# A change to a kernel

A Trainium2 kernel in Tile for eight cores. Each change is traced through the code before it is run; then its result is given, and at the end why.

## The inputs

From the reference program:

~~~python
D_MODEL = 1024
BATCH = 1
SEQ = 512
DEPTH = 1
HEAD_DIM = 64
NSA_HEADS = 8
NSA_KV_GROUPS = 2
NSA_HPG = NSA_HEADS // NSA_KV_GROUPS
CMP_BLOCK = 32
CMP_STRIDE = 16
CMP_HIDDEN = 256
SEL_BLOCK = 64
SEL_TOPK = 16
NSA_WINDOW = 512
Q_BLOCK = 128
FORCE_SCORE = 1e6
DIL_GROUPS = ((128, 1), (512, 4), (2048, 16))
DIL_HPG = 4
DIL_HEADS = DIL_HPG * len(DIL_GROUPS)
DIL_BLOCK = 128
D_FF = -(-8 * D_MODEL // (3 * 256)) * 256
NSA_Q = NSA_HEADS * HEAD_DIM
NSA_KV = 3 * 2 * NSA_KV_GROUPS * HEAD_DIM
NSA_GATE = NSA_HEADS * 3
DIL_QKV = 3 * DIL_HEADS * HEAD_DIM
MERGE_GATE = 2 * D_MODEL
IN_SPLITS = tuple(int(c) for c in np.cumsum([NSA_Q, NSA_KV, NSA_GATE, DIL_QKV]))
D_IN = NSA_Q + NSA_KV + NSA_GATE + DIL_QKV + MERGE_GATE
NSA_OUT = NSA_HEADS * HEAD_DIM
DIL_OUT = DIL_HPG * HEAD_DIM
N_ALIBI = NSA_HEADS + DIL_HEADS
EPS = 1e-6
NEG_INF = -1e30
TINY = 1e-30
kernel_name = "hybrid_nsa_dilated_alibi_trunk"
_drawn_inputs = setup_float32
def setup_float32(seed: int = 0) -> dict:
    key = jax.random.key(0)
    ks = jax.random.split(key, 16)
    def nrm(k, shape, fan):
        return jax.random.normal(k, shape, jnp.float32) * (fan ** -0.5)
    def gain(k, shape):
        return 1.0 + 0.01 * jax.random.normal(k, shape, jnp.float32)
    return {
        "x": jax.random.normal(ks[0], (BATCH, SEQ, D_MODEL), jnp.float32),
        "norm_mix": gain(ks[1], (DEPTH, D_MODEL)),
        "w_in": nrm(ks[2], (DEPTH, D_MODEL, D_IN), D_MODEL),
        "pe_k": 0.1 * jax.random.normal(ks[3], (DEPTH, CMP_BLOCK, HEAD_DIM), jnp.float32),
        "pe_v": 0.1 * jax.random.normal(ks[4], (DEPTH, CMP_BLOCK, HEAD_DIM), jnp.float32),
        "w_ck1": nrm(ks[5], (DEPTH, CMP_BLOCK * HEAD_DIM, CMP_HIDDEN), CMP_BLOCK * HEAD_DIM),
        "w_ck2": nrm(ks[6], (DEPTH, CMP_HIDDEN, HEAD_DIM), CMP_HIDDEN),
        "w_cv1": nrm(ks[7], (DEPTH, CMP_BLOCK * HEAD_DIM, CMP_HIDDEN), CMP_BLOCK * HEAD_DIM),
        "w_cv2": nrm(ks[8], (DEPTH, CMP_HIDDEN, HEAD_DIM), CMP_HIDDEN),
        "w_up_nsa": nrm(ks[9], (DEPTH, NSA_OUT, D_MODEL), NSA_OUT),
        "w_up_dil": nrm(ks[10], (DEPTH, DIL_OUT, D_MODEL), DIL_OUT),
        "w_out": nrm(ks[11], (DEPTH, D_MODEL, D_MODEL), D_MODEL),
        "norm_ffn": gain(ks[12], (DEPTH, D_MODEL)),
        "w_ffn_in": nrm(ks[13], (DEPTH, D_MODEL, 2 * D_FF), D_MODEL),
        "w_ffn_out": nrm(ks[14], (DEPTH, D_FF, D_MODEL), D_FF),
        "norm_final": gain(ks[15], (D_MODEL,)),
    }
def setup_float32(seed=0):
    import zlib
    import numpy as np
    out = dict(_drawn_inputs(seed))
    spreads = {}
    factors = {'norm_mix': 8.0, 'pe_k': 8.0, 'pe_v': 10.514, 'norm_ffn': 33.077, 'norm_final': 32.717}
    for name, (base, spread) in spreads.items():
        noise = np.random.default_rng([zlib.crc32(name.encode()), seed]).standard_normal(out[name].shape)
        drawn = base * np.exp(spread * noise) if base else spread * noise
        out[name] = __import__('jax').numpy.asarray(drawn.astype(out[name].dtype))
    for name, factor in factors.items():
        out[name] = (out[name] * factor).astype(out[name].dtype)
    return out
def setup_inputs():
    return {k: jnp.asarray(v).astype(jnp.bfloat16) for k, v in setup_float32(0).items()}
~~~

## The kernel

This version passes the check below. Parts that the changes do not touch are left out, as marked.

~~~python
import numpy as np
import ml_dtypes
from concourse import mybir
import concourse.bass as bass
from concourse.libnrt import PhysicalAddress, get_dma_mask_from_physical, logical_to_physical_core_id
from concourse.kernels.custom_comms.operand import DstId, remote_transfer
BF = mybir.dt.bfloat16
F16 = mybir.dt.float16
F32 = mybir.dt.float32
ALU = mybir.AluOpType
ACTF = mybir.ActivationFunctionType
AX = mybir.AxisListType
NEG = -1e30
NULL = -1e29
GROUPS = [list(range(8))]
Q, K0, KC, Q0, Q1, Q2, K1, K2, KS, KW = 0, 512, 1024, 1056, 1312, 1568, 1824, 2080, 2336, 2848
QKW, AUGW = 2336, 3360
def input_shard_spec():
    return {}
def _hilo(v):
    hi = v.astype(np.float16)
    lo = (v - hi.astype(np.float64)).astype(np.float16)
    return hi, lo
def _tables():
# ... lines 25 to 29 left out
    def qa(c, off, slope, tt):
        hi, lo = _hilo(-slope * tt)
        aug[c, 0, off:off + len(tt)] = 1
        aug[c, 1, off:off + len(tt)] = 1
        aug[c, 2, off:off + len(tt)] = hi
        aug[c, 3, off:off + len(tt)] = lo
    def ka(c, off, slope, tt):
        hi, lo = _hilo(slope * tt)
        aug[c, 0, off:off + len(tt)] = hi
        aug[c, 1, off:off + len(tt)] = lo
        aug[c, 2, off:off + len(tt)] = 1
        aug[c, 3, off:off + len(tt)] = 1
    posc = np.arange(32) * 16 + 31
    for c in range(8):
        hh, h = c // 2, c % 2
        own = (4 * np.arange(128)[None] + h + 2 * np.arange(2)[:, None]).reshape(-1)
        qa(c, Q, nsa[c], t)
        ka(c, KS, nsa[c], t)
# ... lines 48 to 54 left out
        ka(c, K2, d[2][hh], own)
    m = lambda ok: np.where(ok, 0.0, NEG)
    p = np.arange(128)
    dj = p[:, None] - p[None, :]
    tri = m(dj >= 0)
    tri4 = m((dj >= 0) & (dj % 4 == 0))
    cmN = np.zeros((128, 4, 32))
    for a in range(4):
        cmN[:, a, :] = m((a * 128 + p)[:, None] >= posc[None, :])
    cmN[:, :, 31] = NULL
    cmT = cmN.transpose(2, 1, 0).reshape(32, 512).astype(bf)
    masks = np.concatenate([tri, tri4, tri.T, tri4.T, cmN.reshape(128, 128)], 1).astype(bf)
    dm = np.zeros((2, 128, 514 + 128))
    win = lambda d_: m((d_ >= 0) & (d_ <= 128))
    for h in range(2):
        dm[h, :, 0:514] = win(4 * p[:, None] + h + 2 - np.arange(514)[None, :])
        for r in range(2):
            dm[h, :, 514 + r * 64:578 + r * 64] = win((4 * np.arange(64) + h + 2 * r)[None, :] - p[:, None])
    pair = ((p[:, None] % 64) == (p[None, :] % 64)).astype(np.float32)
    sel = np.zeros((8, 128, 2), np.float32)
    for c in range(8):
        sel[c, :, c % 2] = 1.0
    return (aug.reshape(32, AUGW), masks, dm.astype(bf).reshape(256, -1), pair,
            sel.reshape(1024, 2), np.concatenate([np.eye(128), -np.eye(128)], 1).astype(bf), cmT)
def _p2p(tc, cc, sem, plan):
    for arm in tc.SwitchCoreId([mybir.EngineType.Pool], n=256):
        base = arm.logical - arm.logical % 8
        items = plan(arm.logical % 8)
        per = 16 // len(items)
        taken, sends = 0, []
        for d, dst, src in items:
            pd = logical_to_physical_core_id(base + d, arm.node_id_4, trn_type="TRN2")
            free = get_dma_mask_from_physical(arm.pa.phys, pd) & ~taken
            mask = sum(1 << e for e in [e for e in range(16) if free >> e & 1][:per])
            taken |= mask
            pa = PhysicalAddress.from_phys(pd, node_id=arm.node_id_4)
            sends.append(remote_transfer(dst_ids=[DstId(rid=pa.rid, pnc=pa.pnc)], dma_engine_mask=mask,
                                         remote_sem=sem.sem, src=src, dst=dst))
        cc.remote_dma_fused(sends)
def kernel(tc, ins, outs):
    with tc.manual_schedule():
        _body(tc, ins, outs)
def _body(tc, ins, outs):
    nc = tc.nc
    out = outs[0]
    aug_t, masks_t, dm_t, pair_t, sel_t, id_t, cmT_t = [
        nc.inline_tensor(a, name=f"tb{i}") for i, a in enumerate(_tables())]
    w_in = ins["w_in"][0]
    V, A, P, T, SY = nc.vector, nc.scalar, nc.gpsimd, nc.tensor, nc.sync
    with tc.sbuf_pool(name="sb", bufs=1) as sb, tc.psum_pool(name="ps", bufs=7) as pp:
        cnt = [0]
        def bank(shape, dt=F32):
            cnt[0] += 1
            return pp.tile(shape, dt, name=f"bk{cnt[0]}", tag="bk", bufs=7)
        def st(shape, dt, name, tag=None):
            return sb.tile(shape, dt, name=name, tag=tag or name)
        def mm(o, l, r, s, e):
            T.matmul(o, l, r, start=s, stop=e, skip_group_check=True)
        issued = []
        def ld(dst, src, win=None):
            d = SY.dma_start(out=dst, in_=src)
            issued.append(d.ins)
            if win:
                tc.add_manual_dep(d.ins, issued[-1 - win].name,
                                  mybir.DependencyInfo(mybir.DependencyClass.Sync, mybir.DependencyReason.DATA),
                                  reason="bounded prefetch")
        xt = st([128, 4, 1024], BF, "xt")
        gl = st([16, 128], BF, "gl")
        idb = st([128, 256], BF, "idb")
# ... lines 124 to 129 left out
        pid = SY.partition_id()
# ... lines 131 to 133 left out
        dlv = w_in[:, 1304:3608].rearrange("(k p) (b c) -> p k b c", p=128, c=256)
        def ldw(dst, off, n, win=None):
            ld(dst, w_in[:, bass.ds(off, n)].rearrange("(k p) c -> p k c", p=128), win)
        wA = st([128, 8, 128], BF, "wA")
        wV = st([128, 8, 99], BF, "wV")
        wD = st([128, 8, 6, 64], BF, "wD")
        wD2 = st([128, 8, 2, 64], BF, "wD2")
        wM = st([128, 8, 256], BF, "wM")
        ldw(wA[:, :, 0:64], goff + (mem + mem // 3) * 128, 64)
        ldw(wA[:, :, 64:128], pid * 64, 64)
        ldw(wV[:, :, 0:32], goff + 384 + (mem // 2) * 256 + (mem % 2) * 32, 32)
        ld(wV[:, :, 32:96], dlv[:, :, 6, bass.ds(hoff, 64)])
        ldw(wV[:, :, 96:99], 1280 + pid * 3, 3)
        for b, jj in enumerate((0, 1, 2, 4, 3, 5)):
            ld(wD[:, :, b, :], dlv[:, :, jj, bass.ds(hoff, 64)])
        for b in range(2):
            ld(wD2[:, :, b, :], dlv[:, :, 7 + b, bass.ds(hoff, 64)])
        QK = st([68, QKW], F16, "QK")
        KG = st([68, 2, 512], F16, "KG")
        ld(QK[64:68, :], aug_t[bass.ds(pid * 4, 4), 0:QKW])
        ld(KG[64:68, :, :], aug_t[bass.ds(pid * 4, 4), QKW:AUGW].rearrange("p (b c) -> p b c", b=2))
        dmt = st([128, 642], BF, "dmt")
        ld(dmt[:], dm_t[bass.ds((pid % 2) * 128, 128), :])
        mk = st([128, 384 + 640], BF, "mk")
        ld(mk[:, 384:], masks_t[:])
        wide, dmask, triT, tri4T = mk[:, 0:512], mk[:, 384:640], mk[:, 640:768], mk[:, 768:896]
        ident, nident, cmN = idb[:, 0:128], idb[:, 128:256], mk[:, 896:1024]
        pel = st([8, 128], BF, "pel")
        ld(pel[:, 0:64], ins["pe_k"][0, bass.ds(mem * 8, 8), :])
        ld(pel[:, 64:128], ins["pe_v"][0, bass.ds(mem * 8, 8), :])
        tokm = st([128, 64], F32, "tokm")
        ld(tokm[:], pair_t[:, 0:64])
        selt = st([128, 2], F32, "selt")
        ld(selt[:], sel_t[bass.ds(pid * 128, 128), :])
        ldw(wM[:], 3608 + pid * 256, 256)
        wc = st([128, 8, 256], BF, "wc")
        for i, nm in enumerate(("w_ck1", "w_cv1")):
            ld(wc[i * 64:(i + 1) * 64, :, :],
               ins[nm][0][bass.ds(mem * 512, 512), :].rearrange("(l d) c -> d l c", d=64))
        cmTt = st([32, 512], BF, "cmTt")
        ld(cmTt[:], cmT_t[:])
        cmT = cmTt[:]
        wc2 = st([128, 2, 2, 64], BF, "wc2")
        for i, nm in enumerate(("w_ck2", "w_cv2")):
            ld(wc2[:, i, :, :], ins[nm][0].rearrange("(k p) c -> p k c", p=128))
        W = 3
        wup = st([128, 8, 1024], BF, "wup")
        for q in range(4):
            ld(wup[0:64, 2 * q:2 * q + 2, :], ins["w_up_nsa"][0][q * 128:(q + 1) * 128, :].rearrange("(r p) c -> p r c", p=64), W)
        for q in range(2):
            ld(wup[64:128, 2 * q:2 * q + 2, :], ins["w_up_dil"][0][q * 128:(q + 1) * 128, :].rearrange("(r p) c -> p r c", p=64), W)
        xo = st([128, 512], BF, "xo")
        for hf in range(2):
            ld(xo[hf * 64:(hf + 1) * 64, :], ins["x"][0, bass.ds(pid * 64, 64), hf * 512:(hf + 1) * 512])
        pairm = st([128, 128], F32, "pairm")
        ld(pairm[:], pair_t[:])
        wo = st([128, 8, 1024], BF, "wo")
        for j in range(8):
            ld(wo[:, j, :], ins["w_out"][0][j * 128:(j + 1) * 128, :], W)
        wg = st([128, 8, 2, 352], BF, "wg")
        fv = ins["w_ffn_in"][0].rearrange("(k p) (b c) -> p k b c", p=128, c=2816)
        for q in range(2):
            for b in range(2):
                ld(wg[:, q * 4:q * 4 + 4, b, :], fv[:, q * 4:q * 4 + 4, b, bass.ds(pid * 352, 352)], W)
        wf = st([128, 3, 1024], BF, "wf")
        g3 = st([128, 512], BF, "g3")
        def late_loads(after):
            for kt, n in enumerate((128, 128, 96)):
                ld(wf[0:n, kt, :], ins["w_ffn_out"][0][bass.ds(pid * 352 + kt * 128, n), :])
                tc.add_manual_dep(issued[-1], after.name,
                                  mybir.DependencyInfo(mybir.DependencyClass.Sync, mybir.DependencyReason.DATA),
                                  reason="exchange first")
            for hf in range(2):
                ld(g3[hf * 64:(hf + 1) * 64, :], ins["norm_final"][hf * 512:(hf + 1) * 512].unsqueeze(0).to_broadcast([64, 512]))
        warm = st([1, 2], F32, "warm")
        V.memset(warm[:], 0.0)
        A.activation(warm[:, 1:2], warm[:, 0:1], ACTF.Tanh)
        ones = st([128, 128], BF, "ones")
        V.memset(ones[:], 1.0)
        onesf = st([128, 128], F32, "onesf")
        V.memset(onesf[:], 1.0)
        mhalf = st([128, 1], F32, "mhalf")
        V.memset(mhalf[:], -0.5)
        V.memset(mk[:, 0:384], 0.0)
        vN = st([128, 4, 2, 65], BF, "vN")
# ... lines 219 to 227 left out
        CC = st([128, 528], F16, "CC")
# ... lines 229 to 231 left out
        pwarm = pp.tile([128, 384], F32, name="pwarm", tag="warm", bufs=1)
        def keep_busy(n):
            for _ in range(n):
                mm(pwarm[:], ones[:], mk[:, 0:384], True, True)
# ... lines 236 to 238 left out
        gT = st([128, 16], F32, "gT")
# ... lines 240 to 244 left out
        xs = st([128, 4, 1024], F16, "xs")
        hT = [st([128, 8, 128], F16, f"hT{a}") for a in range(4)]
        hO = st([128, 8, 2, 128], F16, "hO")
        junk = st([128, 1024], BF, "junk")
        junk2 = st([128, 1024], BF, "junk2")
# ... lines 250 to 252 left out
        def norm(a):
            V.tensor_scalar(xs[:, a, :], xt[:, a, :], rr[:, a:a + 1], None, ALU.mult)
            pts[a] = pt = bank([128, 8, 128], F16)
            for k in range(8):
                T.transpose(pt[:, k, :], xs[:, a, k * 128:(k + 1) * 128], id16[:])
        def evac(a, lo, hi):
            V.tensor_tensor(hT[a][:, lo:hi, :], pts[a][:, lo:hi, :], gT[:, lo:hi].unsqueeze(2).to_broadcast([128, hi - lo, 128]), ALU.mult)
        def evac_act(a, lo, hi):
            for k in range(lo, hi):
                A.mul(hT[a][:, k, :], pts[a][:, k, :], gT[:, k:k + 1])
        def ownc(a):
            src = hT[a][:].rearrange("p k (j r h) -> p h k r j", r=2, h=2)[:, bass.ds(par, 1), :, :, :]
            P.tensor_copy(hO[:, :, :, a * 32:(a + 1) * 32], src.rearrange("p a k r j -> p (a k) r j"))
        def projA(a):
            ts = slice(a * 128, (a + 1) * 128)
            for k in range(8):
                mm(pA[:, ts], wA[:, k, :], hT[a][:, k, :], k == 0, k == 7)
            for k in range(8):
                mm(pV[:, a, :], hT[a][:, k, :], wV[:, k, :], k == 0, k == 7)
# ... lines 272 to 305 left out
        VR = st([128, 4, 128], BF, "VR")
        with tc.collective(replica_groups=GROUPS, shared_outs=[CC[:, 0:512], KG[0:64, :, :], VR[:]], sems=3) as cc:
            rk, rv, rp = cc.sems
            passed = cc.remote_sem_update_broadcast(rp).ins
            def kdst(i):
                return (CC[0:64, 0:512], CC[64:128, 0:512], KG[0:64, 0, :], KG[0:64, 1, :])[i]
            _p2p(tc, cc, rk, lambda me: [(me // 4 * 4 + j, kdst(me % 4), ksend[:]) for j in range(4)])
            _p2p(tc, cc, rv, lambda me: [(me // 4 * 4 + j, VR[:, me % 4, :], vsend[:].rearrange("p a c -> p (a c)"))
                                         for j in range(4)])
            cc.wait_inc(rk, 16, acquire=[CC[:, 0:512], KG[0:64, :, :]])
            cc.wait_inc(rp, passed.remote_sem_inc(), acquire=[CC[:, 0:512], KG[0:64, :, :], VR[:]])
            cc.wait_inc(rv, 16, acquire=[VR[:]])
        pDq = bank([128, 2, 256])
        pDk = bank([128, 512])
# ... lines 320 to 322 left out
        def k0_mm(a, k, p0, c0, first, last):
            mm(pDk[p0:p0 + 64, c0:c0 + 128], wD[:, k, 4, :], hT[a][:, k, :], first, last)
# ... lines 325 to 361 left out
        CO = st([128, 8, 31], F16, "CO")
        V.tensor_copy(CO[:], CC[:, bass.ds(vl0, 496)].rearrange("p (n l) -> p l n", l=16)[:, 0:8, :])
        for r, (pa, pb) in enumerate(dil_s):
# ... lines 365 to 370 left out
        gtmp = st([128, 2, 512], F32, "gtmp")
        gsend = st([128, 8, 2, 64], BF, "gsend")
        def gate_bank():
            return bank([128, 512])
        def gate_mm(b, ps, tiles):
            for a in tiles:
                for k in range(8):
                    mm(ps[:, a * 128:(a + 1) * 128], wM[:, k, b * 128:(b + 1) * 128], hT[a][:, k, :], k == 0, k == 7)
        def gate_out(b, ps):
            A.activation(gtmp[:, b, :], ps[:], ACTF.Tanh, scale=0.5)
            P.tensor_scalar(gsend[:, :, b, :], gtmp[:, b, :].rearrange("p (s f) -> p s f", s=8), 0.5, 0.5, ALU.mult, ALU.add)
        mx = st([128, 3, 4], F32, "mx")
        dg = st([128, 3, 4, 128], BF, "dg")
        PT = st([128, 2, 4, 512], BF, "PT")
        oN = []
        def scores(br, tiles):
            for a in tiles:
                n = 128 * (a + 1)
                ps = bank([128, 512])
                mm(ps[:, 0:n], QK[:, Q + a * 128:Q + (a + 1) * 128], KG[:, br - 1, 0:n], True, True)
                V.tensor_tensor_reduce(out=junk[:, 0:n], in0=ps[:, 0:n], in1=wide[:, 384 - 128 * a:512],
                                       scale=1.0, scalar=-3e38, op0=ALU.add, op1=ALU.max,
                                       accum_out=mx[:, br, a:a + 1])
        def diags(br):
            for a in range(4):
                if br == 1:
                    A.mul(dg[:, br, a, :], nident, mx[:, br, a:a + 1])
                else:
                    V.tensor_scalar(dg[:, br, a, :], nident, mx[:, br, a:a + 1], None, ALU.mult)
        def probs(br, kbs):
            ps = bank([128, 512])
            off = 0
            for kb in kbs:
                n = 512 - 128 * kb
                mm(ps[:, off:off + n], KG[:, br - 1, kb * 128:(kb + 1) * 128], QK[:, Q + kb * 128:Q + 512], True, False)
                mm(ps[:, off:off + 128], ident, triT, False, False)
                mm(ps[:, off:off + n], ones[:], dg[:, br, kb:4, :], False, True)
                A.activation(PT[:, br - 1, kb, kb * 128:512], ps[:, off:off + n], ACTF.Exp)
                off += n
        def pvs(br):
            po = bank([128, 4, 65])
            for a in range(4):
                for kb in range(a + 1):
                    mm(po[:, a, :], PT[:, br - 1, kb, a * 128:(a + 1) * 128], vN[:, kb, br - 1, :], kb == 0, kb == a)
            oN.append(po)
# ... lines 416 to 430 left out
        with tc.collective(replica_groups=GROUPS, shared_outs=[hrecv[:]], sems=2) as cc:
            rh, rp = cc.sems
            passed = cc.remote_sem_update_broadcast(rp).ins
            _p2p(tc, cc, rh, lambda me: [(me // 4 * 4 + j, hrecv[:, me % 4, :], hsend[:].rearrange("p b f n -> p (b f n)"))
                                         for j in range(4)])
            cc.wait_inc(rh, 16, acquire=[hrecv[:]])
            cc.wait_inc(rp, passed.remote_sem_inc(), acquire=[hrecv[:]])
        scores(1, (0, 1, 2, 3))
        diags(1)
        P.tensor_copy(vN[:, :, :, 0:64].rearrange("p a b (h c) -> p b h a c", h=2),
                      VR[:].rearrange("p (b h) (a c) -> p b h a c", b=2, a=4))
        pa = bank([128, 4, 2, 64])
        pb = bank([128, 2, 2, 128])
        PD = st([128, 1024], BF, "PD")
# ... lines 445 to 481 left out
        for hf in range(2):
# ... lines 483 to 486 left out
        ps = bank([128, 4, 32])
# ... lines 488 to 514 left out
        PC = st([32, 512], BF, "PC")
# ... lines 516 to 531 left out
        def coef(br, po):
            V.reciprocal(cf[:, br, :], po[:, :, 64])
            V.scalar_tensor_tensor(cf[:, br, :], cf[:, br, :], 1e30, ga[:, :, br], ALU.min, ALU.mult)
        def scaled(br, po, a0, a1):
            V.tensor_tensor(yt[:, br, a0:a1, :], po[:, a0:a1, 0:64],
                            cf[:, br, a0:a1].unsqueeze(2).to_broadcast([128, a1 - a0, 64]), ALU.mult)
# ... lines 538 to 559 left out
        with tc.collective(replica_groups=GROUPS, shared_outs=[yT[:], grecv[:]], sems=2) as cc:
            rg, ry = cc.sems
            i0 = cc.remote_dma_broadcast_einops(grecv[:], gsend[:].rearrange("p s b f -> p s (b f)"),
                                                remote_sem=rg, rearrange="R p S f -> S p R f")
            i1 = cc.remote_dma_broadcast_einops(yT[:], ysrc[:].rearrange("p (s f) -> p s f", s=8),
                                                remote_sem=ry, rearrange="R p S f -> S p R f")
            cc.wait_inc(rg, i0, acquire=[grecv[:]])
            cc.wait_inc(ry, i1, acquire=[yT[:]])
        yD = st([128, 4, 64], BF, "yD")
        ydp = yT[64:128, :, :].rearrange("p (a b) f -> p a b f", b=2)
        d = V.tensor_tensor(yD[64:128, :, :], ydp[:, :, 0, :], ydp[:, :, 1, :], ALU.add)
        late_loads(d.ins)
        gv = grecv[:].rearrange("p r (b f) -> p (r b) f", b=2)
        m1 = st([128, 8, 64], BF, "m1")
        m2 = st([128, 8, 64], BF, "m2")
        mg = st([128, 8, 64], BF, "mg")
        for jh in range(2):
            j4 = slice(jh * 4, jh * 4 + 4)
            ua, ub = bank([128, 4, 64]), bank([128, 4, 64])
            for j in range(4):
                js = slice((jh * 4 + j) * 128, (jh * 4 + j + 1) * 128)
                for r in range(8):
                    mm(ua[:, j, :], wup[0:64, r, js], yT[0:64, r, :], r == 0, r == 7)
                    if r % 2:
                        mm(ub[:, j, :], wup[64:128, r // 2, js], yD[64:128, r // 2, :], r == 1, r == 7)
            V.tensor_tensor(m1[:, j4, :], ua[:], gv[:, jh * 4:jh * 4 + 4, :], ALU.mult)
            V.tensor_tensor(m2[:, j4, :], ub[:], gv[:, 8 + jh * 4:12 + jh * 4, :], ALU.mult)
            V.tensor_tensor(mg[:, j4, :], m1[:, j4, :], m2[:, j4, :], ALU.add)
        x2 = st([128, 512], F32, "x2")
        x2b = st([128, 512], BF, "x2b")
        h2p = [st([128, 4, 64], BF, f"h2p{c}") for c in range(2)]
        hA = [st([128, 8, 256], BF, f"hA{c}") for c in range(2)]
        s2 = st([128, 2], F32, "s2")
        px = [bank([128, 256]), bank([128, 256])]
        def out_mm(c, js):
            for j in js:
                for hf in range(2):
                    o = hf * 512 + c * 256
                    mm(px[c][hf * 64:(hf + 1) * 64, :], mg[:, j, :], wo[:, j, o:o + 256], j == 0, j == 7)
        def flip(c):
            cs = slice(c * 256, (c + 1) * 256)
            V.tensor_tensor(x2b[:, cs], px[c][:], xo[:, cs], ALU.add)
            A.activation(junk2[:, cs], x2b[:, cs], ACTF.Square, accum_out=s2[:, c:c + 1])
            ph2 = bank([128, 2, 128], BF)
            for k in range(2):
                T.transpose(ph2[:, k, :], x2b[:, c * 256 + k * 128:c * 256 + (k + 1) * 128], ident)
            V.tensor_tensor(h2p[c][:].rearrange("p (k h) f -> p k h f", h=2), ph2[:].rearrange("p k (h f) -> p k h f", h=2),
                            gT[:, 8:16].rearrange("p (h k) -> p k h", h=2)[:, 2 * c:2 * c + 2, :].unsqueeze(3).to_broadcast([128, 2, 2, 64]),
                            ALU.mult)
        out_mm(0, range(8))
        out_mm(1, range(4))
        flip(0)
        out_mm(1, range(4, 8))
        flip(1)
        pr = bank([128, 1])
        for c in range(2):
            mm(pr[:], pairm[:], s2[:, c:c + 1], c == 0, c == 1)
        r2 = st([128, 1], F32, "r2")
        V.tensor_scalar(r2[:], pr[:], 1.0 / 1024, 1e-6, ALU.mult, ALU.add)
        keep_busy(4)
        rA = st([128, 8, 64], F32, "rA")
        with tc.collective(replica_groups=GROUPS, shared_outs=[hA[0][:], hA[1][:], rA[:]], sems=3) as cc:
            q0, q1, q2 = cc.sems
            i0 = cc.remote_dma_broadcast_einops(hA[0][:], h2p[0][:].rearrange("p k f -> p (k f)"), remote_sem=q0, repeat="R p f -> S p R f")
            i1 = cc.remote_dma_broadcast_einops(hA[1][:], h2p[1][:].rearrange("p k f -> p (k f)"), remote_sem=q1, repeat="R p f -> S p R f")
            P.tensor_tensor(out=r2[:], in0=r2[:], in1=mhalf[:], op=ALU.pow)
            V.tensor_tensor(x2[:, 0:256], px[0][:], xo[:, 0:256], ALU.add)
            V.tensor_tensor(x2[:, 256:512], px[1][:], xo[:, 256:512], ALU.add)
            dss = st([128, 64], F32, "dss")
            V.tensor_scalar(dss[0:64, :], tokm[0:64, :], r2[0:64, 0:1], None, ALU.mult)
            pr = bank([128, 64])
            mm(pr[:], onesf[0:64, :], dss[0:64, :], True, True)
            r2s = st([128, 64], F32, "r2s")
            V.tensor_copy(r2s[:], pr[:])
            i2 = cc.remote_dma_broadcast_einops(rA[:], r2s[:], remote_sem=q2, repeat="R p f -> S p R f")
            keep_busy(3)
            cc.wait_inc(q0, i0, acquire=[hA[0][:]])
            cc.wait_inc(q1, i1, acquire=[hA[1][:]])
            cc.wait_inc(q2, i2, acquire=[rA[:]])
        A.activation(warm[:, 1:2], warm[:, 0:1], ACTF.Silu)
        rAv = rA[:].rearrange("p r f -> p (r f)")
        aT = st([128, 3, 512], BF, "aT")
        sg = st([128, 3, 512], F32, "sg")
        sizes = (128, 128, 96)
        def ffn_mm(ps, m_, n, b, c):
            for e in range(2):
                for hf in range(2):
                    k = hf * 4 + c * 2 + e
                    s_ = (e * 2 + hf) * 64
                    mm(ps[0:n, :], wg[:, k, b, m_ * 128:m_ * 128 + n], hA[c][:, :, s_:s_ + 64],
                       c == 0 and e == 0 and hf == 0, c == 1 and e == 1 and hf == 1)
        for m_, n in enumerate(sizes):
            pgt, pup = bank([128, 512]), bank([128, 512])
            if m_ == 0:
                ffn_mm(pgt, m_, n, 0, 0)
                ffn_mm(pup, m_, n, 1, 0)
                ffn_mm(pgt, m_, n, 0, 1)
                ffn_mm(pup, m_, n, 1, 1)
            else:
                ffn_mm(pgt, m_, n, 0, 0)
                ffn_mm(pgt, m_, n, 0, 1)
                ffn_mm(pup, m_, n, 1, 0)
                ffn_mm(pup, m_, n, 1, 1)
            V.tensor_tensor(sg[0:n, m_, :], pgt[0:n, :], rAv[0:n, :], ALU.mult)
            A.activation(sg[0:n, m_, :], sg[0:n, m_, :], ACTF.Silu)
            V.tensor_tensor(sg[0:n, m_, :], sg[0:n, m_, :], rAv[0:n, :], ALU.mult)
            V.tensor_tensor(aT[0:n, m_, :], pup[0:n, :], sg[0:n, m_, :], ALU.mult)
        fs = [st([128, 8, 256], BF, f"fs{c}", ("xs", "xt")[c]) for c in range(2)]
        fr = [st([128, 8, 256], BF, f"fr{c}") for c in range(2)]
        x3 = st([128, 512], F32, "x3")
        s3 = st([128, 2], F32, "s3")
        def ffn_out(ps, sp, c, ms):
            for m_ in ms:
                n = sizes[m_]
                for si in range(2):
                    t_ = (sp * 2 + si) * 64
                    for hf in range(2):
                        o = hf * 512 + c * 256
                        mm(ps[hf * 64:(hf + 1) * 64, si, :], aT[0:n, m_, t_:t_ + 64], wf[0:n, m_, o:o + 256],
                           m_ == 0 and si == 0, m_ == 2)
        def fs_out(ps, sp, c):
            dst = fs[c][:, sp * 2:sp * 2 + 2, :]
            if sp % 2:
                A.copy(dst, ps[:])
            else:
                V.tensor_copy(dst, ps[:])
        for c in range(2):
            pss = [bank([128, 2, 256]) for _ in range(2)]
            for sp in range(2):
                ffn_out(pss[sp], sp, c, (0, 1))
            for sp in range(2):
                ffn_out(pss[sp], sp, c, (2,))
                fs_out(pss[sp], sp, c)
            for sp in range(2, 4):
                ps = bank([128, 2, 256])
                ffn_out(ps, sp, c, (0, 1, 2))
                fs_out(ps, sp, c)
        with tc.collective(replica_groups=GROUPS, shared_outs=[fr[0][:], fr[1][:]], sems=2) as cc:
            q0, q1 = cc.sems
            i0 = cc.remote_dma_broadcast_einops(fr[0][:], fs[0][:], remote_sem=q0, rearrange="R p S f -> S p R f")
            i1 = cc.remote_dma_broadcast_einops(fr[1][:], fs[1][:], remote_sem=q1, rearrange="R p S f -> S p R f")
            cc.wait_inc(q0, i0, acquire=[fr[0][:]])
            cc.wait_inc(q1, i1, acquire=[fr[1][:]])
        for c in range(2):
            cs = slice(c * 256, (c + 1) * 256)
            ps = bank([128, 256])
            for r in range(8):
                mm(ps[:], ident, fr[c][:, r, :], r == 0, r == 7)
            if c == 0:
                keep_busy(6)
            V.tensor_tensor(x3[:, cs], ps[:], x2[:, cs], ALU.add)
            A.activation(junk2[:, cs], x3[:, cs], ACTF.Square, accum_out=s3[:, c:c + 1])
        pr = bank([128, 1])
        for c in range(2):
            mm(pr[:], pairm[:], s3[:, c:c + 1], c == 0, c == 1)
        r3 = st([128, 1], F32, "r3")
        V.tensor_scalar(r3[:], pr[:], 1.0 / 1024, 1e-6, ALU.mult, ALU.add)
        V.tensor_tensor(x3[:], x3[:], g3[:], ALU.mult)
        P.tensor_tensor(out=r3[:, 0:1], in0=r3[:, 0:1], in1=mhalf[:], op=ALU.pow)
        yo = st([128, 512], BF, "yo")
        V.tensor_scalar(yo[:], x3[:], r3[:, 0:1], None, ALU.mult)
        ya = st([128, 8, 512], BF, "ya", "wup")
        with tc.collective(replica_groups=GROUPS, shared_outs=[ya[:]], sems=1) as cc:
            (r0,) = cc.sems
            inc = cc.remote_dma_broadcast_einops(ya[:], yo[:], remote_sem=r0, repeat="R p f -> S p R f")
            cc.wait_inc(r0, inc, acquire=[ya[:]])
        for hf, eng in enumerate((SY, A)):
            eng.dma_start(out=out[0, :, hf * 512:(hf + 1) * 512].rearrange("(r t) n -> t r n", r=8),
                          in_=ya[hf * 64:(hf + 1) * 64, :, :])
~~~

## The check

Each version is built for the chip and then run in the instruction-level simulator with its race detector on. The run must end, and the outputs must be finite and agree with the reference within bounds. A version can fail by a data race, a semaphore race, a deadlock, NaN or inf, wrong values, a read of memory that it has not written, or a refusal by the build. The simulator fills memory that was never written with NaN and refuses most reads of bytes that still belong to an earlier tile. Tile gives a tile its slot at its first write; tiles of one tag take their slots in the order in which the code first writes them, while other ready work may be reordered; a deadlock over slots is found when the kernel is built. The race detector takes semaphore waits and drains, with what follows from them, as order. Queue order serves between TensorE's matmuls and transposes, except in the row-tile case below; on another engine it does not order a compute instruction's write after an earlier compute instruction's read, whatever the distance. It also counts as data races, when nothing orders them, two engines on one PSUM bank and 32-partition quadrant, reads included; two matmuls from different row tiles of one tiling mode into one bank and quadrant; and two Pool instructions in which different Q7 cores both read or both write the same 16 partitions, the cores being counted from each operand's start partition. A wait on an engine's compute instruction covers its earlier compute instructions. Most reads of SBUF or PSUM bytes last written under another tensor's name are refused, padding included.

## Change 1, to the kernel above

~~~diff
--- before.py
+++ after.py
@@ -70,7 +70,8 @@
         dm[h, :, 0:514] = win(4 * p[:, None] + h + 2 - np.arange(514)[None, :])
         for r in range(2):
             dm[h, :, 514 + r * 64:578 + r * 64] = win((4 * np.arange(64) + h + 2 * r)[None, :] - p[:, None])
-    pair = ((p[:, None] % 64) == (p[None, :] % 64)).astype(np.float32)
+    same = ((p[:, None] % 32) == (p[None, :] % 32)).astype(np.float32)
+    pair = np.concatenate([same / 1024, same[:, 0:32]], 1)
     sel = np.zeros((8, 128, 2), np.float32)
     for c in range(8):
         sel[c, :, c % 2] = 1.0
@@ -91,6 +92,20 @@
             sends.append(remote_transfer(dst_ids=[DstId(rid=pa.rid, pnc=pa.pnc)], dma_engine_mask=mask,
                                          remote_sem=sem.sem, src=src, dst=dst))
         cc.remote_dma_fused(sends)
+def _gather0(tc, cc, sem, ends, whole):
+    for arm in tc.SwitchCoreId([mybir.EngineType.Pool], n=256):
+        me = arm.logical % 8
+        base = arm.logical - me
+        phys = lambda r: logical_to_physical_core_id(base + r, arm.node_id_4, trn_type="TRN2")
+        to = phys(0)
+        mask = get_dma_mask_from_physical(arm.pa.phys, to)
+        pa = PhysicalAddress.from_phys(to, node_id=arm.node_id_4)
+        dst, src = ends(me)
+        cc.remote_dma_fused([remote_transfer(dst_ids=[DstId(rid=pa.rid, pnc=pa.pnc)], dma_engine_mask=mask,
+                                             remote_sem=sem.sem, src=src, dst=dst)])
+        if me == 0:
+            n = sum(bin(get_dma_mask_from_physical(phys(r), to)).count("1") for r in range(8))
+            cc.wait_inc(sem, n, acquire=[whole])
 def kernel(tc, ins, outs):
     with tc.manual_schedule():
         _body(tc, ins, outs)
@@ -161,8 +176,9 @@
         pel = st([8, 128], BF, "pel")
         ld(pel[:, 0:64], ins["pe_k"][0, bass.ds(mem * 8, 8), :])
         ld(pel[:, 64:128], ins["pe_v"][0, bass.ds(mem * 8, 8), :])
-        tokm = st([128, 64], F32, "tokm")
-        ld(tokm[:], pair_t[:, 0:64])
+        ptab = st([128, 160], F32, "ptab")
+        ld(ptab[:], pair_t[:])
+        pairm, tokm = ptab[:, 0:128], ptab[0:32, 128:160]
         selt = st([128, 2], F32, "selt")
         ld(selt[:], sel_t[bass.ds(pid * 128, 128), :])
         ldw(wM[:], 3608 + pid * 256, 256)
@@ -182,29 +198,28 @@
             ld(wup[0:64, 2 * q:2 * q + 2, :], ins["w_up_nsa"][0][q * 128:(q + 1) * 128, :].rearrange("(r p) c -> p r c", p=64), W)
         for q in range(2):
             ld(wup[64:128, 2 * q:2 * q + 2, :], ins["w_up_dil"][0][q * 128:(q + 1) * 128, :].rearrange("(r p) c -> p r c", p=64), W)
-        xo = st([128, 512], BF, "xo")
-        for hf in range(2):
-            ld(xo[hf * 64:(hf + 1) * 64, :], ins["x"][0, bass.ds(pid * 64, 64), hf * 512:(hf + 1) * 512])
-        pairm = st([128, 128], F32, "pairm")
-        ld(pairm[:], pair_t[:])
         wo = st([128, 8, 1024], BF, "wo")
         for j in range(8):
-            ld(wo[:, j, :], ins["w_out"][0][j * 128:(j + 1) * 128, :], W)
+            ld(wo[:, j, :], ins["w_out"][0][j * 128:(j + 1) * 128, :], 5)
         wg = st([128, 8, 2, 352], BF, "wg")
         fv = ins["w_ffn_in"][0].rearrange("(k p) (b c) -> p k b c", p=128, c=2816)
         for q in range(2):
             for b in range(2):
-                ld(wg[:, q * 4:q * 4 + 4, b, :], fv[:, q * 4:q * 4 + 4, b, bass.ds(pid * 352, 352)], W)
+                ld(wg[:, q * 4:q * 4 + 4, b, :], fv[:, q * 4:q * 4 + 4, b, bass.ds(pid * 352, 352)], 5)
+        xo = st([128, 2, 256], BF, "xo")
+        xov = ins["x"][0, bass.ds(pid * 64, 64), :].rearrange("(h t) (q n) -> q t h n", h=2, q=4)
+        for q in range(4):
+            ld(xo[q * 32:(q + 1) * 32, :, :], xov[q])
         wf = st([128, 3, 1024], BF, "wf")
-        g3 = st([128, 512], BF, "g3")
+        g3 = st([128, 256], BF, "g3")
         def late_loads(after):
             for kt, n in enumerate((128, 128, 96)):
                 ld(wf[0:n, kt, :], ins["w_ffn_out"][0][bass.ds(pid * 352 + kt * 128, n), :])
                 tc.add_manual_dep(issued[-1], after.name,
                                   mybir.DependencyInfo(mybir.DependencyClass.Sync, mybir.DependencyReason.DATA),
                                   reason="exchange first")
-            for hf in range(2):
-                ld(g3[hf * 64:(hf + 1) * 64, :], ins["norm_final"][hf * 512:(hf + 1) * 512].unsqueeze(0).to_broadcast([64, 512]))
+            for q in range(4):
+                ld(g3[q * 32:(q + 1) * 32, :], ins["norm_final"][q * 256:(q + 1) * 256].unsqueeze(0).to_broadcast([32, 256]))
         warm = st([1, 2], F32, "warm")
         V.memset(warm[:], 0.0)
         A.activation(warm[:, 1:2], warm[:, 0:1], ACTF.Tanh)
@@ -585,144 +600,162 @@
             V.tensor_tensor(m1[:, j4, :], ua[:], gv[:, jh * 4:jh * 4 + 4, :], ALU.mult)
             V.tensor_tensor(m2[:, j4, :], ub[:], gv[:, 8 + jh * 4:12 + jh * 4, :], ALU.mult)
             V.tensor_tensor(mg[:, j4, :], m1[:, j4, :], m2[:, j4, :], ALU.add)
-        x2 = st([128, 512], F32, "x2")
-        x2b = st([128, 512], BF, "x2b")
-        h2p = [st([128, 4, 64], BF, f"h2p{c}") for c in range(2)]
-        hA = [st([128, 8, 256], BF, f"hA{c}") for c in range(2)]
+        x2b = st([128, 2, 256], BF, "x2b")
+        x2l = st([128, 2, 256], BF, "x2l")
+        x2 = st([128, 2, 256], F32, "x2")
+        h2p = [st([128, 256], BF, f"h2p{c}") for c in range(2)]
+        hA = [st([128, 8, 256], BF, f"hA{c}", ("wM", "wc")[c]) for c in range(2)]
+        rA = [st([128, 8, 32], F32, f"rA{c}") for c in range(2)]
         s2 = st([128, 2], F32, "s2")
+        r2 = st([128, 2], F32, "r2")
+        dss = st([32, 2, 32], F32, "dss")
+        r2s = st([128, 2, 32], F32, "r2s")
         px = [bank([128, 256]), bank([128, 256])]
+        def quarters(o, l, rhs, s_, e_):
+            for q in range(4):
+                T.matmul(o[q * 32:(q + 1) * 32, :], l, rhs[:, q * 256:(q + 1) * 256], start=s_, stop=e_,
+                         skip_group_check=True, tile_position=(0, q * 32))
         def out_mm(c, js):
             for j in js:
-                for hf in range(2):
-                    o = hf * 512 + c * 256
-                    mm(px[c][hf * 64:(hf + 1) * 64, :], mg[:, j, :], wo[:, j, o:o + 256], j == 0, j == 7)
+                quarters(px[c], mg[:, j, c * 32:(c + 1) * 32], wo[:, j, :], j == 0, j == 7)
+        def rms(s_col, r_col):
+            pr = bank([128, 1])
+            mm(pr[:], pairm, s_col, True, True)
+            V.tensor_scalar(r_col, pr[:], 1e-6, None, ALU.add)
+            P.tensor_tensor(out=r_col, in0=r_col, in1=mhalf[:], op=ALU.pow)
         def flip(c):
-            cs = slice(c * 256, (c + 1) * 256)
-            V.tensor_tensor(x2b[:, cs], px[c][:], xo[:, cs], ALU.add)
-            A.activation(junk2[:, cs], x2b[:, cs], ACTF.Square, accum_out=s2[:, c:c + 1])
-            ph2 = bank([128, 2, 128], BF)
+            V.tensor_tensor(x2b[:, c, :], px[c][:], xo[:, c, :], ALU.add)
+            A.activation(junk2[:, 0:256], x2b[:, c, :], ACTF.Square, accum_out=s2[:, c:c + 1])
+            ph2 = bank([128, 2, 4, 32], BF)
             for k in range(2):
-                T.transpose(ph2[:, k, :], x2b[:, c * 256 + k * 128:c * 256 + (k + 1) * 128], ident)
-            V.tensor_tensor(h2p[c][:].rearrange("p (k h) f -> p k h f", h=2), ph2[:].rearrange("p k (h f) -> p k h f", h=2),
-                            gT[:, 8:16].rearrange("p (h k) -> p k h", h=2)[:, 2 * c:2 * c + 2, :].unsqueeze(3).to_broadcast([128, 2, 2, 64]),
-                            ALU.mult)
-        out_mm(0, range(8))
+                T.transpose(ph2[:, k, :, :], x2b[:, c, k * 128:(k + 1) * 128], ident)
+            V.tensor_tensor(h2p[c][:].rearrange("p (k q t) -> p k q t", k=2, q=4), ph2[:],
+                            gT[:, 8:16].rearrange("p (q k) -> p k q", k=2).unsqueeze(3).to_broadcast([128, 2, 4, 32]), ALU.mult)
+        def scales(c):
+            V.tensor_scalar(dss[:, c, :], tokm, r2[0:32, c:c + 1], None, ALU.mult)
+            pr = bank([128, 32])
+            mm(pr[:], onesf[0:32, :], dss[:, c, :], True, True)
+            V.tensor_copy(r2s[:, c, :], pr[:])
+        out_mm(0, range(4))
         out_mm(1, range(4))
+        out_mm(0, range(4, 8))
+        out_mm(1, range(4, 6))
         flip(0)
-        out_mm(1, range(4, 8))
+        out_mm(1, range(6, 8))
         flip(1)
-        pr = bank([128, 1])
+        aT = [st([128, 3, 256], BF, f"aT{c}") for c in range(2)]
+        wx = st([128, 8, 192], BF, "wx")
+        with tc.collective(replica_groups=GROUPS, shared_outs=[hA[0][:], hA[1][:], rA[0][:], rA[1][:]], sems=4) as cc:
+            qs = cc.sems
+            bc = lambda dst, src, q: cc.remote_dma_broadcast_einops(dst, src, remote_sem=q, repeat="R p f -> S p R f")
+            i0 = bc(hA[0][:], h2p[0][:], qs[0])
+            rms(s2[:, 0:1], r2[:, 0:1])
+            i1 = bc(hA[1][:], h2p[1][:], qs[1])
+            scales(0)
+            i2 = bc(rA[0][:], r2s[:, 0, :], qs[2])
+            rms(s2[:, 1:2], r2[:, 1:2])
+            scales(1)
+            i3 = bc(rA[1][:], r2s[:, 1, :], qs[3])
+            cc.wait_inc(qs[0], i0, acquire=[hA[0][:]])
+            cc.wait_inc(qs[1], i1, acquire=[hA[1][:]])
+            cc.wait_inc(qs[2], i2, acquire=[rA[0][:]])
+            cc.wait_inc(qs[3], i3, acquire=[rA[1][:]])
+        A.activation(warm[:, 1:2], warm[:, 0:1], ACTF.Silu)
+        for b in range(2):
+            P.tensor_copy(wx[:, :, b * 64:(b + 1) * 64], wg[:, :, b, 256:320])
+        for b in range(2):
+            P.tensor_copy(wx[:, :, 128 + b * 32:160 + b * 32], wg[:, :, b, 320:352])
+        V.tensor_tensor(x2[:, 0, :], px[0][:], xo[:, 0, :], ALU.add)
+        V.tensor_tensor(x2[:, 1, :], px[1][:], xo[:, 1, :], ALU.add)
+        V.tensor_tensor(x2l[:], x2[:], x2b[:], ALU.subtract)
+        gua = st([128, 4, 2, 256], F32, "gu", "PT")
+        gu = [[gua[:, c * 2 + m, :, :] for m in range(2)] for c in range(2)]
+        gv2 = [st([128, 256], F32, f"gv{c}") for c in range(2)]
+        gw = st([128, 256], F32, "gw")
+        rv = [rA[c][:].rearrange("p r f -> p (r f)") for c in range(2)]
+        tok = lambda c, k: hA[c][:].rearrange("p r (k q t) -> p k q r t", k=2, q=4)[:, k % 2, k // 2, :, :]
+        def ffn_in(c):
+            for m_ in range(2):
+                ps = bank([128, 2, 256])
+                for b in range(2):
+                    for k in range(8):
+                        mm(ps[:, b, :], wg[:, k, b, m_ * 128:(m_ + 1) * 128], tok(c, k), k == 0, k == 7)
+                g = gu[c][m_]
+                for b in range(2):
+                    V.tensor_tensor(g[:, b, :], ps[:, b, :], rv[c], ALU.mult)
+                    if b == 0:
+                        A.activation(g[:, 0, :], g[:, 0, :], ACTF.Silu)
+                V.tensor_tensor(aT[c][:, m_, :], g[:, 0, :], g[:, 1, :], ALU.mult)
+            ps = bank([128, 256])
+            for k in range(8):
+                mm(ps[:], wx[:, k, 0:128], tok(c, k), k == 0, k == 7)
+            g = gv2[c]
+            V.tensor_tensor(g[:], ps[:], rv[c], ALU.mult)
+            gs = gu[c][0][64:128, 0, :]
+            A.activation(gs, g[0:64, :], ACTF.Silu)
+            V.tensor_tensor(aT[c][0:64, 2, :], gs, g[64:128, :], ALU.mult)
+        ffn_in(0)
+        ffn_in(1)
+        ps = bank([128, 256])
+        for k in range(8):
+            for c in range(2):
+                mm(ps[c * 64:(c + 1) * 64, :], wx[:, k, 128:192], tok(c, k), k == 0, k == 7)
         for c in range(2):
-            mm(pr[:], pairm[:], s2[:, c:c + 1], c == 0, c == 1)
-        r2 = st([128, 1], F32, "r2")
-        V.tensor_scalar(r2[:], pr[:], 1.0 / 1024, 1e-6, ALU.mult, ALU.add)
-        keep_busy(4)
-        rA = st([128, 8, 64], F32, "rA")
-        with tc.collective(replica_groups=GROUPS, shared_outs=[hA[0][:], hA[1][:], rA[:]], sems=3) as cc:
-            q0, q1, q2 = cc.sems
-            i0 = cc.remote_dma_broadcast_einops(hA[0][:], h2p[0][:].rearrange("p k f -> p (k f)"), remote_sem=q0, repeat="R p f -> S p R f")
-            i1 = cc.remote_dma_broadcast_einops(hA[1][:], h2p[1][:].rearrange("p k f -> p (k f)"), remote_sem=q1, repeat="R p f -> S p R f")
-            P.tensor_tensor(out=r2[:], in0=r2[:], in1=mhalf[:], op=ALU.pow)
-            V.tensor_tensor(x2[:, 0:256], px[0][:], xo[:, 0:256], ALU.add)
-            V.tensor_tensor(x2[:, 256:512], px[1][:], xo[:, 256:512], ALU.add)
-            dss = st([128, 64], F32, "dss")
-            V.tensor_scalar(dss[0:64, :], tokm[0:64, :], r2[0:64, 0:1], None, ALU.mult)
-            pr = bank([128, 64])
-            mm(pr[:], onesf[0:64, :], dss[0:64, :], True, True)
-            r2s = st([128, 64], F32, "r2s")
-            V.tensor_copy(r2s[:], pr[:])
-            i2 = cc.remote_dma_broadcast_einops(rA[:], r2s[:], remote_sem=q2, repeat="R p f -> S p R f")
-            keep_busy(3)
-            cc.wait_inc(q0, i0, acquire=[hA[0][:]])
-            cc.wait_inc(q1, i1, acquire=[hA[1][:]])
-            cc.wait_inc(q2, i2, acquire=[rA[:]])
-        A.activation(warm[:, 1:2], warm[:, 0:1], ACTF.Silu)
-        rAv = rA[:].rearrange("p r f -> p (r f)")
-        aT = st([128, 3, 512], BF, "aT")
-        sg = st([128, 3, 512], F32, "sg")
+            o = c * 64
+            V.tensor_tensor(gw[o:o + 64, :], ps[o:o + 64, :], rv[c][o:o + 64, :], ALU.mult)
+            gs = gu[c][1][o + 32:o + 64, 0, :]
+            A.activation(gs, gw[o:o + 32, :], ACTF.Silu)
+            V.tensor_tensor(aT[c][64:96, 2, :], gs, gw[o + 32:o + 64, :], ALU.mult)
+        fs = [st([128, 8, 256], BF, f"fs{c}", ("xs", "xt")[c]) for c in range(2)]
+        fr = [st([128, 8, 256], BF, f"fr{c}", ("hO", "gtmp")[c]) for c in range(2)]
+        ya = [st([128, 8, 256], BF, f"ya{c}", ("wup", "wo")[c]) for c in range(2)]
+        x3 = st([128, 2, 256], F32, "x3")
+        s3 = st([128, 2], F32, "s3")
+        r3 = st([128, 2], F32, "r3")
+        yo = st([128, 2, 256], BF, "yo")
         sizes = (128, 128, 96)
-        def ffn_mm(ps, m_, n, b, c):
-            for e in range(2):
-                for hf in range(2):
-                    k = hf * 4 + c * 2 + e
-                    s_ = (e * 2 + hf) * 64
-                    mm(ps[0:n, :], wg[:, k, b, m_ * 128:m_ * 128 + n], hA[c][:, :, s_:s_ + 64],
-                       c == 0 and e == 0 and hf == 0, c == 1 and e == 1 and hf == 1)
-        for m_, n in enumerate(sizes):
-            pgt, pup = bank([128, 512]), bank([128, 512])
-            if m_ == 0:
-                ffn_mm(pgt, m_, n, 0, 0)
-                ffn_mm(pup, m_, n, 1, 0)
-                ffn_mm(pgt, m_, n, 0, 1)
-                ffn_mm(pup, m_, n, 1, 1)
-            else:
-                ffn_mm(pgt, m_, n, 0, 0)
-                ffn_mm(pgt, m_, n, 0, 1)
-                ffn_mm(pup, m_, n, 1, 0)
-                ffn_mm(pup, m_, n, 1, 1)
-            V.tensor_tensor(sg[0:n, m_, :], pgt[0:n, :], rAv[0:n, :], ALU.mult)
-            A.activation(sg[0:n, m_, :], sg[0:n, m_, :], ACTF.Silu)
-            V.tensor_tensor(sg[0:n, m_, :], sg[0:n, m_, :], rAv[0:n, :], ALU.mult)
-            V.tensor_tensor(aT[0:n, m_, :], pup[0:n, :], sg[0:n, m_, :], ALU.mult)
-        fs = [st([128, 8, 256], BF, f"fs{c}", ("xs", "xt")[c]) for c in range(2)]
-        fr = [st([128, 8, 256], BF, f"fr{c}") for c in range(2)]
-        x3 = st([128, 512], F32, "x3")
-        s3 = st([128, 2], F32, "s3")
-        def ffn_out(ps, sp, c, ms):
-            for m_ in ms:
-                n = sizes[m_]
-                for si in range(2):
-                    t_ = (sp * 2 + si) * 64
-                    for hf in range(2):
-                        o = hf * 512 + c * 256
-                        mm(ps[hf * 64:(hf + 1) * 64, si, :], aT[0:n, m_, t_:t_ + 64], wf[0:n, m_, o:o + 256],
-                           m_ == 0 and si == 0, m_ == 2)
-        def fs_out(ps, sp, c):
-            dst = fs[c][:, sp * 2:sp * 2 + 2, :]
-            if sp % 2:
-                A.copy(dst, ps[:])
-            else:
-                V.tensor_copy(dst, ps[:])
-        for c in range(2):
-            pss = [bank([128, 2, 256]) for _ in range(2)]
-            for sp in range(2):
-                ffn_out(pss[sp], sp, c, (0, 1))
-            for sp in range(2):
-                ffn_out(pss[sp], sp, c, (2,))
-                fs_out(pss[sp], sp, c)
-            for sp in range(2, 4):
-                ps = bank([128, 2, 256])
-                ffn_out(ps, sp, c, (0, 1, 2))
-                fs_out(ps, sp, c)
-        with tc.collective(replica_groups=GROUPS, shared_outs=[fr[0][:], fr[1][:]], sems=2) as cc:
-            q0, q1 = cc.sems
-            i0 = cc.remote_dma_broadcast_einops(fr[0][:], fs[0][:], remote_sem=q0, rearrange="R p S f -> S p R f")
-            i1 = cc.remote_dma_broadcast_einops(fr[1][:], fs[1][:], remote_sem=q1, rearrange="R p S f -> S p R f")
-            cc.wait_inc(q0, i0, acquire=[fr[0][:]])
-            cc.wait_inc(q1, i1, acquire=[fr[1][:]])
-        for c in range(2):
-            cs = slice(c * 256, (c + 1) * 256)
-            ps = bank([128, 256])
-            for r in range(8):
-                mm(ps[:], ident, fr[c][:, r, :], r == 0, r == 7)
-            if c == 0:
-                keep_busy(6)
-            V.tensor_tensor(x3[:, cs], ps[:], x2[:, cs], ALU.add)
-            A.activation(junk2[:, cs], x3[:, cs], ACTF.Square, accum_out=s3[:, c:c + 1])
-        pr = bank([128, 1])
-        for c in range(2):
-            mm(pr[:], pairm[:], s3[:, c:c + 1], c == 0, c == 1)
-        r3 = st([128, 1], F32, "r3")
-        V.tensor_scalar(r3[:], pr[:], 1.0 / 1024, 1e-6, ALU.mult, ALU.add)
-        V.tensor_tensor(x3[:], x3[:], g3[:], ALU.mult)
-        P.tensor_tensor(out=r3[:, 0:1], in0=r3[:, 0:1], in1=mhalf[:], op=ALU.pow)
-        yo = st([128, 512], BF, "yo")
-        V.tensor_scalar(yo[:], x3[:], r3[:, 0:1], None, ALU.mult)
-        ya = st([128, 8, 512], BF, "ya", "wup")
-        with tc.collective(replica_groups=GROUPS, shared_outs=[ya[:]], sems=1) as cc:
-            (r0,) = cc.sems
-            inc = cc.remote_dma_broadcast_einops(ya[:], yo[:], remote_sem=r0, repeat="R p f -> S p R f")
-            cc.wait_inc(r0, inc, acquire=[ya[:]])
-        for hf, eng in enumerate((SY, A)):
-            eng.dma_start(out=out[0, :, hf * 512:(hf + 1) * 512].rearrange("(r t) n -> t r n", r=8),
-                          in_=ya[hf * 64:(hf + 1) * 64, :, :])
+        def ffn_out(c):
+            pss = [bank([128, 2, 256]) for _ in range(4)]
+            for ms in ((0, 1), (2,)):
+                for dp in range(4):
+                    for m_ in ms:
+                        n = sizes[m_]
+                        for e in range(2):
+                            t_ = (dp * 2 + e) * 32
+                            quarters(pss[dp][:, e, :], aT[c][0:n, m_, t_:t_ + 32], wf[0:n, m_, :], m_ == 0 and e == 0, m_ == 2)
+                    if ms == (2,):
+                        dst = fs[c][:, dp * 2:dp * 2 + 2, :]
+                        if dp % 2:
+                            A.copy(dst, pss[dp][:])
+                        else:
+                            V.tensor_copy(dst, pss[dp][:])
+        outv = out[0].rearrange("(r h t) (q n) -> h q t r n", r=8, h=2, q=4)
+        with tc.collective(replica_groups=GROUPS, shared_outs=[fr[0][:], fr[1][:], ya[0][:], ya[1][:]], sems=4) as cc:
+            qs = cc.sems
+            ps3 = []
+            def final(c):
+                A.activation(junk2[:, 0:256], ps3[c][:], ACTF.Square, accum_out=s3[:, c:c + 1])
+                V.tensor_tensor(x3[:, c, :], ps3[c][:], g3[:], ALU.mult)
+                rms(s3[:, c:c + 1], r3[:, c:c + 1])
+                V.tensor_scalar(yo[:, c, :], x3[:, c, :], r3[:, c:c + 1], None, ALU.mult)
+                _gather0(tc, cc, qs[2 + c], lambda me: (ya[c][:, me, :], yo[:, c, :]), ya[c][:])
+                for q in range(4):
+                    eng = A if c and q % 2 else SY
+                    eng.dma_start(out=outv[c][q], in_=ya[c][q * 32:(q + 1) * 32, :, :])
+            def total(c):
+                ps = bank([128, 256])
+                mm(ps[:], ident, x2b[:, c, :], True, False)
+                mm(ps[:], ident, x2l[:, c, :], False, False)
+                for r in range(8):
+                    mm(ps[:], ident, fr[c][:, r, :], False, r == 7)
+                ps3.append(ps)
+            inc = []
+            for c in range(2):
+                ffn_out(c)
+                inc.append(cc.remote_dma_broadcast_einops(fr[c][:], fs[c][:], remote_sem=qs[c], rearrange="R p S f -> S p R f"))
+            for c in range(2):
+                cc.wait_inc(qs[c], inc[c], acquire=[fr[c][:]])
+                total(c)
+                if c == 0:
+                    keep_busy(4)
+                final(c)
~~~

### Trace

1. The diff, in order.
- `pair` becomes `[128, 160]`: `same / 1024`, then `same[:, 0:32]`.
- `_gather0` is new: every core sends to core 0, and the wait sits under `if me == 0`.
- `ptab` replaces `tokm` and `pairm`. `xo` becomes `[128, 2, 256]`, `g3` `[128, 256]`, and some load windows go from 3 to 5.
- The out-projection now splits 64 tokens into two halves c and 1024 features into four quarters q, with partition = q*32+t. `hA` takes tags `wM`, `wc`; `rA` is two tiles; the collective has 4 semaphores.
- The FFN is rewritten with `wx`, `gua` (tag `PT`), `gv2`, `gw` and two `aT`.
- The last two collectives merge into one with 4 semaphores; `fr` takes tags `hO`, `gtmp`, and `ya` takes `wup`, `wo`.

2. Does the table still give the mean square? `same` is 1 where p%32 agrees, so `pairm` sums the four quarters of one token and divides by 1024. `rms` adds 1e-6 and applies pow -0.5 with `mhalf`. Rows 0 to 31 of `same[:, 0:32]` are an identity, so `dss` is a 32x32 diagonal of r. `onesf[0:32, :]` then copies r to 128 partitions. The values agree.

3. Residual layout. `xov[q]` is `[t, h, n]`, 32x2x256, into `xo[q*32:(q+1)*32]`. `px[c]` takes `mg[:, j, c*32:(c+1)*32]` against `wo[:, j, q*256:...]`, so partition q*32+t matches.

4. PSUM bits in `quarters`. For j=0 each q starts in its own 32-partition quadrant, and the Trainium skill's PSUM page limits the clear to bank x written quadrants. So q=3's start leaves q=0 alone. The row tile is 0 throughout and the outputs begin at 0, 32, 64, 96, matching `tile_position`. In `ffn_out`, m_=0, e=0 starts; e=1 finds cleared bits in columns 256 to 511 and overwrites; m_=1 and 2 add. In `ffn_in`, b=1's start clears bits only after b=0's eight matmuls are complete. All are sound.

5. Does the transpose keep feature order? `ph2[:, k, q, t]` holds feature q*256+k*128+p. `gT` column 8+2q+k has that feature. `tok(c, k)` picks `k % 2`, `k // 2`, so k=5 picks (1, 2), feature 640 = 5*128. `wg[:, 5]` matches, and its free order r,t matches `rv`.

6. The tails. `wx[:, :, 0:128]` holds gate columns 256-319 and up columns 256-319, so gate lands on partitions 0-63 and up on 64-127. The Silu result goes to `gu[c][0][64:128, 0, :]`, so both Vector inputs start at 64. For c=1 the last tail has o=64: gate at 64, `gs` at 96, up at 96, output 64. The input quadrants agree. The two c outputs of the shared bank occupy disjoint quadrants in one row tile. The old contents of `gu` were already consumed by `aT[c][:, m_, :]`, a dependency on the same tile.

7. Slots. `hA` is 8*256*2 = 4096 bytes, as are `wM` and `wc`. `fr` is 4096, as are `hO` and `gtmp`. `gua` is 4*2*256*4 = 8192, equal to `PT`. `ya[c]` is 4096 inside 16384. `sg` and several standalone tiles go, so space does not grow.

8. Banks with 7 buffers. `px` holds two until the x2 adds. `flip`, `rms` and `scales` each add one that is drained promptly. `ffn_out` takes four, freed by the copies. `total` and `rms` need at most a few more. No slot cycle appears. In `final`, Scalar and Vector both read `ps3[c]`; the same tensor and bank is serialised by the dependency tracking, so no bank conflict follows.

9. Pool order and semaphores at the end. Pool issues both `fr` broadcasts, waits `qs[0]`, does the pow, enters `_gather0`, and on core 0 waits `qs[2]`. Core 0 has already sent both `fr` chunks, on which the other cores' sends depend, so no cycle forms. `n` sums the mask bits of all eight senders. `_p2p` waits 16 for four senders of four engines each, one increment per engine, so the count agrees. `qs[2]` and `qs[3]` are separate.

10. Who writes `ya` on each core? The destination is `to = phys(0)` in every arm, with `dst = ya[c][:, me, :]`. On core 0 eight sends fill columns 0 to 7. On core 3 its own send leaves for core 0, and no send targets core 3. The removed code had `remote_dma_broadcast_einops(ya[:], yo[:], ...)`, which reached all cores.

11. Is the read of `ya` restricted to core 0? The lines are `for q in range(4):` and `eng.dma_start(out=outv[c][q], in_=ya[c][q * 32:(q + 1) * 32, :, :])`. They stand in `final`, after `_gather0` has returned, outside its `SwitchCoreId` arms and `if me == 0`. Every core runs all eight DMAs. On core 3, `ya[0]` sits in the slot of `wup`, whose bytes `ld(wup[...])` wrote, and `ya[1]` sits in `wo`'s. No printed line writes them under the name `ya` there. The `acquire=[whole]` is also inside the arm and moves no data.

12. Could anything else fill those bytes? `shared_outs` lists `ya[0][:]` and `ya[1][:]`, but a listing is not a store. So core 3 reads 32 partitions of bytes last written under `wup`. The check refuses such a read. Even if it did not, those cores would store weight bytes into `out`; whether their outputs are compared is not shown.

13. Weighing. The arithmetic, bits, banks and semaphores close in steps 2 to 9. The certain fault on every schedule is the output DMA on cores 1 to 7, first met at c=0, q=0 from `ya[0]`. The forecast is a read that still holds another tile's data. The remaining doubt is whether reads on cores other than 0 are held to that rule.

Verdict before the run: it reads memory that it has not written, or goes out of bounds (chance of passing: 30 in 100).

### Result

The version read memory that it had not written, or went out of bounds.

~~~text
concourse.bass_interp.WorkerFailure: Worker process crashed during simulation: 2 (exit code 1), 3 (exit code 1), 4 (exit code 1), 5 (exit code 1), 6 (exit code 1), 7 (exit code 1), 8 (exit code 1)
Worker 2 raised RuntimeError: Attempt to read data for sbuf tensor ya0_2039 (id: 111) accessed memory that's potentially conflicting with
- wup_156 (line 125, id: 24)
(The other workers' errors are in this exception's `raised`, and on stderr.)
~~~

## Trying a fix

Step 11 found this fault: worker 2's message has `ya0_2039` reading bytes of `wup_156`; workers 2 to 8 crashed, worker 1 is absent. Only core 0 receives `ya`, so its loads must stand beside its wait, under `if me == 0`, keeping the gather.

~~~diff
--- before.py
+++ after.py
@@ -93,5 +93,5 @@
                                          remote_sem=sem.sem, src=src, dst=dst))
         cc.remote_dma_fused(sends)
-def _gather0(tc, cc, sem, ends, whole):
+def _gather0(tc, cc, sem, ends, whole, store):
     for arm in tc.SwitchCoreId([mybir.EngineType.Pool], n=256):
         me = arm.logical % 8
@@ -107,4 +107,5 @@
             n = sum(bin(get_dma_mask_from_physical(phys(r), to)).count("1") for r in range(8))
             cc.wait_inc(sem, n, acquire=[whole])
+            store()
 def kernel(tc, ins, outs):
     with tc.manual_schedule():
@@ -739,8 +740,8 @@
                 rms(s3[:, c:c + 1], r3[:, c:c + 1])
                 V.tensor_scalar(yo[:, c, :], x3[:, c, :], r3[:, c:c + 1], None, ALU.mult)
-                _gather0(tc, cc, qs[2 + c], lambda me: (ya[c][:, me, :], yo[:, c, :]), ya[c][:])
-                for q in range(4):
-                    eng = A if c and q % 2 else SY
-                    eng.dma_start(out=outv[c][q], in_=ya[c][q * 32:(q + 1) * 32, :, :])
+                def store():
+                    for q in range(4):
+                        P.dma_start(out=outv[c][q], in_=ya[c][q * 32:(q + 1) * 32, :, :])
+                _gather0(tc, cc, qs[2 + c], lambda me: (ya[c][:, me, :], yo[:, c, :]), ya[c][:], store)
             def total(c):
                 ps = bank([128, 256])
~~~

Inside the arm the four loads of each `ya[c]` run only on core 0 and wait for that arm's count; Pool, the only engine of the switch, issues them. Cores 1 to 7 no longer touch the bytes. The main risk is that their `out` stays unwritten: if it is compared, the run ends in NaN. A wrong count `n`, or a race that the crash hid, is the lesser risk. Chance of passing: 60 in 100.

The patched version passed the check.

The run confirms that the narrowed read satisfies the check; the patched version was not run on a chip. The patch cures the fault for the check and keeps the gather. It gives up issue from `SY` and `A`: all eight output DMAs come from Pool. "must stand beside its wait" is too strong: a broadcast to all cores would also define the reads. That `out` is not compared on cores 1 to 7 is likely, not shown.

## Why change 1 failed

The rule that decides the case comes from the check as stated: most reads of SBUF or PSUM bytes last written under another tensor's name are refused. The failures of workers 2 to 8 show that each core's own memory is held to it. Before the change, `remote_dma_broadcast_einops(ya[:], yo[:], ...)` pushed every slice to every core, so the output DMAs, which all cores ran, read bytes written as `ya` everywhere.

By the code, a chip (not run) would store stale weight bytes into `out` on cores 1 to 7, while core 0 would still store the rows gathered into its own `ya`. That does no harm to the result if, as the pass makes likely, the result is taken from core 0.

On a chip. Only the checker objects to this; by the code and the pages no harm to the result on a chip follows (not run).

The trace in hindsight. Steps 10 and 11 decided it, and they hold.

Step 9 is false in "Pool issues both `fr` broadcasts, waits `qs[0]`" and "on core 0 waits `qs[2]`". `cc.wait_inc` by default executes nothing and holds no engine; this core's later reads and writes of the buffers in `acquire=` wait for the count. The conclusion that no cycle forms is unaffected.

The doubt of step 13, whether cores other than 0 are held to the rule, is settled: worker 2's read was refused. Step 12's doubt about comparison is likely settled too: in the patched version no printed line writes `out` on cores 1 to 7, and it passed.

To carry over. When a broadcast into a tile is narrowed to a gather on one core, check that every later read of that tile is narrowed too, or that the other cores write it under its own name, above all when its slot is reused by tag.
